# A change to a kernel

A Trainium2 kernel in Tile for eight cores. Each change is traced through the code before it is run; then its result is given, and at the end why.

## The inputs

From the reference program:

~~~python
D_MODEL = 1024
BATCH = 1
SEQ = 1024
DEPTH = 1
ATTN_WIDTH = D_MODEL // 2
ATTN_HEAD_DIM = 64
N_ATTN_HEADS = ATTN_WIDTH // ATTN_HEAD_DIM
MLSTM_WIDTH = D_MODEL - ATTN_WIDTH
N_MLSTM_HEADS = 4
MLSTM_HEAD_DIM = MLSTM_WIDTH // N_MLSTM_HEADS
MLSTM_CHUNK = 64
CONV_WIDTH = 4
DILATED_PATTERNS = ((128, 1), (512, 4), (2048, 16))
ATTN_BLOCK = 128
ATTN_SCALE = ATTN_HEAD_DIM ** -0.5
D_FF = ((8 * D_MODEL // 3 + 255) // 256) * 256
N_MOD = 6
RMS_EPS = 1e-6
IN_SPLITS = (ATTN_WIDTH, ATTN_WIDTH, ATTN_WIDTH,
             MLSTM_WIDTH, MLSTM_WIDTH, MLSTM_WIDTH,
             MLSTM_WIDTH,
             N_MLSTM_HEADS, N_MLSTM_HEADS)
IN_COLS = sum(IN_SPLITS)
kernel_name = "hymba_dilated_attn_mlstm_adaln_block"
_drawn_inputs = setup_float32
def setup_float32(seed: int = 0) -> dict:
    key = jax.random.key(0)
    ks = jax.random.split(key, 20)
    f32 = jnp.float32
    D = D_MODEL
    def nrm(k, shape, scale):
        return jax.random.normal(k, shape, f32) * scale
    b_ada = nrm(ks[15], (DEPTH, N_MOD * D), 0.02)
    gate_cols = jnp.zeros((N_MOD, D), f32).at[2].set(1.0).at[5].set(1.0).reshape(-1)
    b_ada = b_ada + gate_cols
    f_bias = jnp.linspace(3.0, 6.0, N_MLSTM_HEADS, dtype=f32)[None, :]
    return {
        "x": nrm(ks[0], (BATCH, SEQ, D), 1.0),
        "c": nrm(ks[1], (BATCH, D), 1.0),
        "g_mix": 1.0 + nrm(ks[2], (DEPTH, D), 0.02),
        "w_in": nrm(ks[3], (DEPTH, D, IN_COLS), D ** -0.5),
        "w_conv": nrm(ks[4], (DEPTH, CONV_WIDTH, 2 * MLSTM_WIDTH), CONV_WIDTH ** -0.5),
        "b_conv": nrm(ks[5], (DEPTH, 2 * MLSTM_WIDTH), 0.02),
        "b_igate": nrm(ks[6], (DEPTH, N_MLSTM_HEADS), 0.1),
        "b_fgate": f_bias + nrm(ks[7], (DEPTH, N_MLSTM_HEADS), 0.1),
        "q_norm_g": 1.0 + nrm(ks[8], (DEPTH, ATTN_HEAD_DIM), 0.02),
        "k_norm_g": 1.0 + nrm(ks[9], (DEPTH, ATTN_HEAD_DIM), 0.02),
        "mlstm_norm_g": 1.0 + nrm(ks[10], (DEPTH, MLSTM_WIDTH), 0.02),
        "w_out": nrm(ks[11], (DEPTH, D, D), D ** -0.5),
        "g_ffn": 1.0 + nrm(ks[12], (DEPTH, D), 0.02),
        "w_gate": nrm(ks[13], (DEPTH, D, D_FF), D ** -0.5),
        "w_up": nrm(ks[14], (DEPTH, D, D_FF), D ** -0.5),
        "w_down": nrm(ks[16], (DEPTH, D_FF, D), D_FF ** -0.5),
        "w_ada": nrm(ks[17], (DEPTH, D, N_MOD * D), 0.1 * D ** -0.5),
        "b_ada": b_ada,
    }
def setup_float32(seed=0):
    import zlib
    import numpy as np
    out = dict(_drawn_inputs(seed))
    spreads = {}
    factors = {'g_mix': 4.175,
     'b_conv': 55.541,
     'b_igate': 200.0,
     'q_norm_g': 8.0,
     'k_norm_g': 8.0,
     'mlstm_norm_g': 18.813,
     'g_ffn': 4.129}
    for name, (base, spread) in spreads.items():
        noise = np.random.default_rng([zlib.crc32(name.encode()), seed]).standard_normal(out[name].shape)
        drawn = base * np.exp(spread * noise) if base else spread * noise
        out[name] = __import__('jax').numpy.asarray(drawn.astype(out[name].dtype))
    for name, factor in factors.items():
        out[name] = (out[name] * factor).astype(out[name].dtype)
    return out
def setup_inputs():
    return {k: jnp.asarray(v).astype(jnp.bfloat16) for k, v in setup_float32(0).items()}
~~~

## The kernel

This version passes the check below.

~~~python
import math
import numpy as np
import ml_dtypes
from concourse import mybir, bass
from concourse.libnrt import PhysicalAddress, get_dma_mask_from_physical
from concourse.replica_groups import logical_to_physical_core_id
A8 = ("core_a", "core_b", "hbm")
RG = [list(range(8))]
BF = mybir.dt.bfloat16
F16 = mybir.dt.float16
F32 = mybir.dt.float32
ACT = mybir.ActivationFunctionType
ALU = mybir.AluOpType
AX = mybir.AxisListType
EPS = 1e-6
NEG = -1e30
def input_shard_spec():
    return {
        "w_ada": (None, A8, None),
        "c": (None, A8),
        "w_gate": (None, None, ("core_a", "core_b")),
        "w_up": (None, None, ("core_a", "core_b")),
    }
def _mult(rel):
    m = ((rel >= 0) & (rel <= 128)).astype(np.float64)
    m += (rel >= 0) & (rel <= 512) & (rel % 4 == 0)
    m += (rel >= 0) & (rel % 16 == 0)
    return m
def _constants():
    k = np.arange(128)[:, None]
    u = np.arange(1024)[None, :]
    m = _mult(u - k)
    with np.errstate(divide="ignore"):
        key_major = np.where(m > 0, np.log(m), NEG)
    query_major = np.where(_mult(k - (u - 896)) > 0, 0.0, NEG)
    ident = np.eye(128)
    cbf = np.concatenate([ident, key_major, query_major], axis=1).astype(ml_dtypes.bfloat16)
    j = np.arange(128)[None, :]
    tri = (k <= j).astype(np.float32)
    cf = np.concatenate([ident.astype(np.float32), tri], axis=1).astype(np.float32)
    late = np.where(k > j, -NEG, 0.0).astype(np.float32)
    zero, full = np.zeros((128, 128), np.float32), np.full((128, 128), -NEG, np.float32)
    mask2 = np.stack([np.concatenate([late, full], 1), np.concatenate([zero, late], 1)]).astype(np.float32)
    sel = (np.arange(8)[None, :, None] == 2 * np.arange(4)[None, None, :] + np.arange(2)[:, None, None]).astype(np.float32)
    return cbf, cf, mask2, sel
def kernel(tc, ins, outs):
    nc = tc.nc
    out = outs[0]
    cbf_np, cf_np, mask2_np, sel_np = _constants()
    cbf_d = nc.inline_tensor(cbf_np, name="cbf")
    cf_d = nc.inline_tensor(cf_np, name="cf")
    mask2_d = nc.inline_tensor(mask2_np, name="mask2")
    sel_d = nc.inline_tensor(sel_np, name="sel")
    pid = nc.partition_id()
    half = pid % 2
    head = pid // 2
    w_in = ins["w_in"][0].rearrange("(k p) c -> p k c", p=128)
    x = ins["x"][0]
    ENG = mybir.EngineType
    with (
        tc.sbuf_pool(name="w", bufs=1) as W,
        tc.sbuf_pool(name="s", bufs=1) as S,
        tc.sbuf_pool(name="t2", bufs=2) as T2,
        tc.psum_pool(name="ps", bufs=2) as PS,
        tc.manual_schedule(engines={ENG.PE, ENG.Activation, ENG.DVE, ENG.Pool}),
    ):
        def ps_one(name, shape=(128, 512), dt=F32):
            return PS.tile(list(shape), dt, name=name, tag="one", bufs=8)
        def after(load, anchor):
            tc.add_manual_dep(load.ins, anchor.ins.name, mybir.DependencyInfo(mybir.DependencyClass.Sync, mybir.DependencyReason.DATA), reason="hold back prefetch")
        c_t = S.tile([128, 1], BF, name="c_t")
        wada = W.tile([128, 6144], BF, name="wada", tag="wada")
        nc.sync.dma_start(out=wada[:, 0:2048], in_=ins["w_ada"][0][:, 0:2048])
        nc.sync.dma_start(out=c_t[:], in_=ins["c"].rearrange("o p -> p o"))
        onesf = S.tile([128, 128], F32, name="onesf")
        nc.vector.memset(onesf[:], 1.0)
        warm = S.tile([1, 2], F32, name="warm")
        nc.scalar.activation(out=warm[:, 1:2], in_=onesf[0:1, 0:1], func=ACT.Silu)
        xt = W.tile([128, 8, 1024], BF, name="xt", tag="xt")
        for b in range(4):
            nc.sync.dma_start(out=xt[:, b, :], in_=x[b * 128:(b + 1) * 128, :])
        cbf = W.tile([128, 128 + 2048], BF, name="cbf_t")
        nc.scalar.dma_start(out=cbf[:, 0:128], in_=cbf_d[:, 0:128])
        ident = cbf[:, 0:128]
        bT = cbf[:, 128:1152]
        bQ = cbf[:, 1152:2176]
        prow = S.tile([64, 128], BF, name="prow")
        nc.scalar.dma_start(out=prow[0:48, :], in_=ins["b_ada"].rearrange("o (t p) -> (o t) p", p=128))
        nc.scalar.dma_start(out=prow[48:56, :], in_=ins["g_mix"].rearrange("o (t p) -> (o t) p", p=128))
        nc.scalar.dma_start(out=prow[56:64, :], in_=ins["g_ffn"].rearrange("o (t p) -> (o t) p", p=128))
        gb = S.tile([128, 2], BF, name="gb")
        prow2 = S.tile([16, 128], BF, name="prow2")
        nc.vector.memset(prow2[:], 0.0)
        nhalf = S.tile([128, 8], F32, name="nhalf")
        nc.vector.memset(nhalf[:], -0.5)
        zrow = S.tile([128, 1], BF, name="zrow")
        nc.vector.memset(zrow[:], 0.0)
        hT = W.tile([128, 8, 1028], F16, name="hT", tag="hT")
        nc.vector.memset(hT[:, :, 0:4], 0.0)
        kraw = S.tile([128, 1028], BF, name="kraw", tag="kraw")
        nc.vector.memset(kraw[:, 0:4], 0.0)
        va1 = S.tile([128, 8, 66], BF, name="va1")
        vm1 = S.tile([128, 8, 130], BF, name="vm1")
        nc.vector.memset(va1[:, :, 64:66], 1.0)
        nc.vector.memset(vm1[:, :, 128:130], 1.0)
        kT = S.tile([66, 1024], F16, name="kT", tag="kT")
        qT = S.tile([66, 1024], F16, name="qT", tag="qT")
        identh = S.tile([128, 128], F16, name="identh")
        nc.vector.tensor_copy(out=identh[:], in_=ident)
        epsc = S.tile([128, 1], F32, name="epsc")
        nc.vector.memset(epsc[:], EPS)
        onec = S.tile([128, 128], BF, name="onec")
        nc.vector.memset(onec[:], 1.0)
        qraw = S.tile([128, 4, 132], BF, name="qraw")
        kc = S.tile([128, 1024], BF, name="kc", tag="kc")
        qc = S.tile([128, 4, 128], BF, name="qc")
        th = S.tile([128, 4, 128], F32, name="th")
        xg = S.tile([128, 2, 8], F32, name="xg")
        ssq = S.tile([128, 8, 2], F32, name="ssq")
        rsq = S.tile([128, 8, 2], F32, name="rsq")
        atk = S.tile([128, 8, 128], BF, name="atk")
        xh = W.tile([128, 8, 1024], F16, name="xh", tag="wd1")
        ss = S.tile([128, 8], F32, name="ss")
        rs = S.tile([128, 8], F32, name="rs")
        pT_all = W.tile([128, 4608], BF, name="pT_all")
        pofs = [kb * 1024 - 64 * kb * (kb - 1) for kb in range(8)]
        mx = S.tile([128, 8], F32, name="mx")
        mx2 = S.tile([128, 8], F32, name="mx2")
        mneg = S.tile([128, 8, 2], F16, name="mneg")
        catA = S.tile([128, 8, 128], BF, name="catA")
        catM = S.tile([128, 4, 2, 128], BF, name="catM")
        mods = S.tile([128, 48], F32, name="mods")
        par = S.tile([128, 64], F32, name="par")
        par2 = S.tile([128, 16], F32, name="par2")
        wi = W.tile([128, 8, 712], BF, name="wi")
        NTOK = 328
        def rsqrt_mean(dst, ssum, n, width):
            t = T2.tile([128, 8], F32, name="rsq_t", tag="rsq", bufs=4)
            nc.gpsimd.tensor_scalar(out=t[:, 0:width], in0=ssum, scalar1=1.0 / n, scalar2=EPS, op0=ALU.mult, op1=ALU.add)
            nc.gpsimd.tensor_tensor(out=dst, in0=t[:, 0:width], in1=nhalf[:, 0:width], op=ALU.pow)
        cs = S.tile([128, 1], BF, name="cs")
        nc.scalar.activation(out=cs[:], in_=c_t[:], func=ACT.Silu)
        def ada_partial(lo, hi):
            n = hi - lo
            pm = ps_one("pm", (128, n))
            for t in range(lo, hi):
                nc.tensor.matmul(pm[:, t - lo:t - lo + 1], lhsT=wada[:, t * 128:(t + 1) * 128], rhs=cs[:], start=True, stop=True)
            mp = S.tile([128, n], F32, name=f"mp{lo}")
            nc.vector.tensor_copy(out=mp[:], in_=pm[:])
            ma = S.tile([128, 8, n], F32, name=f"ma{lo}")
            with tc.collective(replica_groups=RG, shared_outs=[ma[:]], sems=1) as cc:
                (recv,) = cc.sems
                cc.remote_dma_broadcast_einops(ma[:], mp[:], remote_sem=recv, repeat="R p f -> S p R f")
                cc.wait_inc(recv, 16, acquire=[ma[:]])
            gate_t = S.tile([1, 1], F32, name=f"gate{lo}")
            return ma, nc.gpsimd.tensor_copy(out=gate_t[:], in_=mp[0:1, 0:1])
        def ada_finish(lo, hi, ma):
            nc.vector.tensor_reduce(out=mods[:, lo:hi], in_=ma[:].rearrange("p r t -> p t r"), axis=AX.X, op=ALU.add)
            nc.vector.tensor_tensor(out=mods[:, lo:hi], in0=mods[:, lo:hi], in1=par[:, lo:hi], op=ALU.add)
        maA, gateA = ada_partial(0, 16)
        pparam = ps_one("pparam", (128, 64), BF)
        nc.tensor.transpose(out=pparam[:], in_=prow[:], identity=ident[0:64, 0:64])
        nc.vector.tensor_copy(out=par[:], in_=pparam[:])
        def held(**kw):
            after(nc.sync.dma_start(**kw), gateA)
        def load_wi(lo, n, off):
            held(out=wi[:, :, lo:lo + n], in_=w_in[:, :, off if isinstance(off, slice) else bass.ds(off, n)])
        wc = ins["w_conv"][0]
        load_wi(0, 64, pid * 64)
        load_wi(64, 64, 512 + pid * 64)
        load_wi(128, 64, 1024 + pid * 64)
        load_wi(192, 128, 2560 + head * 128)
        load_wi(320, 8, slice(3584, 3592))
        held(out=gb[:, 0:1], in_=ins["b_igate"][:, bass.ds(head, 1)].to_broadcast([128, 1]))
        held(out=gb[:, 1:2], in_=ins["b_fgate"][:, bass.ds(head, 1)].to_broadcast([128, 1]))
        held(out=xt[:, 4, :], in_=x[512:640, :])
        held(out=xt[:, 5, :], in_=x[640:768, :])
        held(out=prow2[8:9, 0:64], in_=ins["q_norm_g"][:, :])
        held(out=prow2[9:10, 0:64], in_=ins["k_norm_g"][:, :])
        held(out=xt[:, 6, :], in_=x[768:896, :])
        held(out=xt[:, 7, :], in_=x[896:1024, :])
        held(out=prow2[0:4, :], in_=wc[:, bass.ds(head * 128, 128)])
        held(out=prow2[4:8, :], in_=wc[:, bass.ds(512 + head * 128, 128)])
        for a in range(2):
            held(out=prow2[10 + a:11 + a, :], in_=ins["b_conv"][:, bass.ds(512 * a + head * 128, 128)])
        load_wi(328, 128, 2048 + head * 128)
        held(out=cbf[:, 1152:2176], in_=cbf_d[:, 1152:2176])
        held(out=wada[:, 2048:6144], in_=ins["w_ada"][0][:, 2048:6144])
        cf = W.tile([128, 256], F32, name="cf_t")
        held(out=cf[:], in_=cf_d[:, :])
        identf, tri = cf[:, 0:128], cf[:, 128:256]
        held(out=cbf[:, 128:1152], in_=cbf_d[:, 128:1152])
        load_wi(456, 128, 1536 + head * 128)
        load_wi(584, 128, 3072 + head * 128)
        ng = S.tile([128, 128], BF, name="ng")
        held(out=ng[:], in_=ins["mlstm_norm_g"][:, bass.ds(head * 128, 128)].to_broadcast([128, 128]))
        mask2 = S.tile([128, 2, 128], F32, name="mask2_t")
        sel = S.tile([8, 4], F32, name="sel_t")
        held(out=sel[:], in_=sel_d[bass.ds(half, 1), :, :].rearrange("o r i -> (o r) i"))
        held(out=mask2[:], in_=mask2_d[bass.ds(half, 1), :, :].rearrange("o p (a t) -> (o p) a t", a=2))
        pts = {}
        pt2 = {}
        pws = {}
        def sq_x(b):
            if b not in (1, 3, 4, 6):
                junk = T2.tile([128, 1024], BF, name="junk", tag="junk")
                nc.scalar.activation(out=junk[:], in_=xt[:, b, :], func=ACT.Square, accum_out=ss[:, b:b + 1])
            else:
                junk = T2.tile([128, 1024], BF, name="junkv", tag="junk")
                nc.vector.tensor_tensor_reduce(out=junk[:], in0=xt[:, b, :], in1=xt[:, b, :], scale=1.0, scalar=0.0, op0=ALU.mult, op1=ALU.add, accum_out=ss[:, b:b + 1])
            rsqrt_mean(rs[:, b:b + 1], ss[:, b:b + 1], 1024, 1)
        def nrm_x(b):
            nc.vector.tensor_scalar(out=xh[:, b, :], in0=xt[:, b, :], scalar1=rs[:, b:b + 1], scalar2=None, op0=ALU.mult)
        def x_T(b):
            if b % 4 == 0:
                for j in range(4):
                    pts[j] = ps_one(f"pt{j}", (128, 2, 512), F16)
            b4 = b % 4
            for k in range(8):
                nc.tensor.transpose(out=pts[k // 2][:, k % 2, b4 * 128:(b4 + 1) * 128], in_=xh[:, b, k * 128:(k + 1) * 128], identity=identh[:])
        def ev_hT(hh):
            for k in (0, 4, 6, 1, 5, 2, 7, 3):
                src = pts[k // 2][:, k % 2, :]
                dst = hT[:, k, 4 + hh * 512:4 + hh * 512 + 512]
                if k in (4, 5, 7):
                    nc.scalar.activation(out=dst, in_=src, func=ACT.Identity, scale=sc1[:, k:k + 1], bias=mods[:, k:k + 1])
                else:
                    nc.vector.tensor_scalar(out=dst, in0=src, scalar1=sc1[:, k:k + 1], scalar2=mods[:, k:k + 1], op0=ALU.mult, op1=ALU.add)
        toks = {}
        def tp(b):
            pw = ps_one("pw", (128, NTOK))
            for n, k in enumerate((0, 4, 1, 6, 5, 2, 7, 3)):
                nc.tensor.matmul(pw[:], lhsT=hT[:, k, 4 + b * 128:132 + b * 128], rhs=wi[:, k, 0:NTOK], start=n == 0, stop=n == 7)
            for a in range(2):
                junk = T2.tile([128, 64], BF, name="sqj", tag="sqj")
                nc.scalar.activation(out=junk[:], in_=pw[:, a * 64:a * 64 + 64], func=ACT.Square, accum_out=ssq[:, b, a:a + 1])
            toks[b] = T2.tile([128, NTOK], F32, name="tok", tag="tok", bufs=3)
            nc.scalar.copy(out=toks[b][:], in_=pw[:])
            rsqrt_mean(rsq[:, b, :], ssq[:, b, :], 64, 2)
            nc.gpsimd.tensor_copy(out=va1[:, b, 0:64], in_=toks[b][:, 128:192])
            nc.gpsimd.tensor_copy(out=vm1[:, b, 0:128], in_=toks[b][:, 192:320])
        qks = {}
        def qkn(b):
            for g in range(2):
                nc.vector.tensor_scalar(out=xg[:, g, b:b + 1], in0=toks[b][:, bass.ds(320 + 4 * g + head, 1)], scalar1=gb[:, g:g + 1], scalar2=None, op0=ALU.add)
            qks[b] = T2.tile([128, 2, 64], F16, name="qk", tag="qk", bufs=4)
            nc.vector.tensor_tensor(out=qks[b][:], in0=toks[b][:, 0:128].rearrange("p (a d) -> p a d", a=2), in1=rsq[:, b, :].unsqueeze(2).to_broadcast([128, 2, 64]), op=ALU.mult)
        def qkT(b):
            if b % 4 == 0:
                pt2[0] = ps_one("pt2", (64, 2, 512), F16)
            for a in range(2):
                nc.tensor.transpose(out=pt2[0][:, a, (b % 4) * 128:(b % 4) * 128 + 128], in_=qks[b][:, a, :], identity=identh[:])
        def ev_qk(hh):
            nc.vector.tensor_scalar(out=kT[0:64, hh * 512:hh * 512 + 512], in0=pt2[0][:, 1, :], scalar1=gqk[:, 0:1], scalar2=None, op0=ALU.mult)
            nc.vector.tensor_scalar(out=qT[0:64, hh * 512:hh * 512 + 512], in0=pt2[0][:, 0, :], scalar1=par2[0:64, 8:9], scalar2=None, op0=ALU.mult)
        pks = {}
        def km(hh, lo=0, hi=8):
            if lo == 0:
                pks[hh] = ps_one("pk")
            for k in range(lo, hi):
                nc.tensor.matmul(pks[hh][:], lhsT=wi[:, k, 328:456], rhs=hT[:, k, 4 + hh * 512:516 + hh * 512], start=k == 0, stop=k == 7)
            if hi == 8:
                nc.scalar.copy(out=kraw[:, 4 + hh * 512:516 + hh * 512], in_=pks[hh][:])
        def qm(hh):
            pq = ps_one("pq", (128, 2, 132))
            for i2 in range(2):
                off = 1 + (hh * 4 + i2 * 2) * 128
                for k in range(8):
                    nc.tensor.matmul(pq[:, i2, 0:131], lhsT=wi[:, k, 456:584], rhs=hT[:, k, bass.ds(half * 128 + off, 131)], start=k == 0, stop=k == 7)
            nc.scalar.copy(out=qraw[:, 2 * hh:2 * hh + 2, 0:131], in_=pq[:, :, 0:131])
        def og(hh):
            po = ps_one("po", (128, 2, 128))
            for i2 in range(2):
                off = 4 + (hh * 4 + i2 * 2) * 128
                for k in range(8):
                    nc.tensor.matmul(po[:, i2, :], lhsT=hT[:, k, bass.ds(half * 128 + off, 128)], rhs=wi[:, k, 584:712], start=k == 0, stop=k == 7)
            nc.scalar.activation(out=th[:, 2 * hh:2 * hh + 2, :], in_=po[:], func=ACT.Tanh, scale=0.5)
        convs = {}
        def conv_silu(src, taps, row, dst, name):
            pc = ps_one("pc")
            for j in range(4):
                nc.tensor.matmul(pc[:], lhsT=dw[:, taps + j, :], rhs=src(j), start=j == 0, stop=j == 3)
            tk = T2.tile([128, 512], F32, name="tk", tag="f2k", bufs=3)
            nc.scalar.activation(out=tk[:], in_=pc[:], func=ACT.Tanh, scale=0.5, bias=hbias[:, row:row + 1])
            (nc.vector if name == "q" else nc.gpsimd).tensor_scalar(out=tk[:], in0=tk[:], scalar1=1.0, scalar2=None, op0=ALU.add)
            convs[name] = lambda: nc.vector.scalar_tensor_tensor(out=dst, in0=pc[:], scalar=par2[:, 10 + row:11 + row], in1=tk[:], op0=ALU.add, op1=ALU.mult)
        def conv_k(hh):
            conv_silu(lambda j: kraw[:, 1 + hh * 512 + j:513 + hh * 512 + j], 4, 1, kc[:, hh * 512:hh * 512 + 512], f"k{hh}")
        def conv_q():
            conv_silu(lambda j: qraw[:, :, j:j + 128], 0, 0, qc[:].rearrange("p i t -> p (i t)"), "q")
        p1s = {}
        def p1_mm(qb):
            L = (qb + 1) * 128
            p1s[qb] = []
            for n in range(0, L, 512):
                e = min(L, n + 512)
                pp = ps_one("p1")
                nc.tensor.matmul(pp[:, 0:e - n], lhsT=qT[0:64, qb * 128:(qb + 1) * 128], rhs=kT[0:64, n:e], start=True, stop=True)
                p1s[qb].append((n, e, pp))
        def p1_max(qb):
            L = (qb + 1) * 128
            for n, e, pp in p1s[qb]:
                mjunk = T2.tile([128, 512], BF, name="mjunk", tag="mjunk")
                acc = (mx if n == 0 else mx2)[:, qb:qb + 1]
                nc.vector.tensor_tensor_reduce(out=mjunk[:, 0:e - n], in0=pp[:, 0:e - n], in1=bQ[:, 1024 - L + n:1024 - L + e], scale=1.0, scalar=-3e38, op0=ALU.add, op1=ALU.max, accum_out=acc)
        def p1(qb):
            p1_mm(qb)
            p1_max(qb)
        def neg_max(g):
            gs = slice(4 * g, 4 * g + 4)
            if g == 1:
                nc.vector.tensor_tensor(out=mx[:, gs], in0=mx[:, gs], in1=mx2[:, gs], op=ALU.max)
            nc.vector.tensor_scalar(out=mneg[:, gs, 0], in0=mx[:, gs], scalar1=-1.0 / 64, scalar2=None, op0=ALU.mult)
            nc.vector.scalar_tensor_tensor(out=mneg[:, gs, 1], in0=mx[:, gs], scalar=-1.0 / 64, in1=mneg[:, gs, 0], op0=ALU.mult, op1=ALU.subtract)
        def max_T(g):
            pmt = ps_one("pmt", (66, 512), F16)
            for b4 in range(4):
                nc.tensor.transpose(out=pmt[64:66, b4 * 128:(b4 + 1) * 128], in_=mneg[:, 4 * g + b4, :], identity=identh[:])
            if g:
                nc.scalar.copy(out=qT[64:66, 512:1024], in_=pmt[64:66, :])
            else:
                nc.vector.tensor_copy(out=qT[64:66, 0:512], in_=pmt[64:66, :])
        def p2(g, kb):
            lo = max(kb * 128, g * 512)
            hi = (g + 1) * 512
            n = hi - lo
            u = lo - kb * 128
            pp = ps_one("p2")
            nc.tensor.matmul(pp[:, 0:n], lhsT=kT[:, kb * 128:(kb + 1) * 128], rhs=qT[:, lo:hi], start=True, stop=False)
            nc.tensor.matmul(pp[:, 0:n], lhsT=ident, rhs=bT[:, u:u + n], start=False, stop=True)
            nc.scalar.activation(out=pT_all[:, pofs[kb] + u:pofs[kb] + u + n], in_=pp[:, 0:n], func=ACT.Exp)
        def pv_mm(g):
            pv = ps_one("pv", (128, 4, 66))
            for b4 in range(4):
                qb = 4 * g + b4
                for kb in range(qb + 1):
                    o = pofs[kb] + (qb - kb) * 128
                    nc.tensor.matmul(pv[:, b4, 0:65], lhsT=pT_all[:, o:o + 128], rhs=va1[:, kb, 0:65], start=kb == 0, stop=kb == qb)
            rd = T2.tile([128, 4], F32, name="rd", tag="rd")
            nc.vector.reciprocal(out=rd[:], in_=pv[:, :, 64])
            nc.vector.tensor_tensor(out=atk[:, 4 * g:4 * g + 4, bass.ds(half * 64, 64)], in0=pv[:, :, 0:64], in1=rd[:].unsqueeze(2).to_broadcast([128, 4, 64]), op=ALU.mult)
        def pv_T(g):
            pat = ps_one("pat", (128, 512), BF)
            for b4 in range(4):
                nc.tensor.transpose(out=pat[:, b4 * 128:(b4 + 1) * 128], in_=atk[:, 4 * g + b4, :], identity=ident)
            nc.vector.tensor_copy(out=catA[:, 4 * g:4 * g + 4, :], in_=pat[:].rearrange("p (b t) -> p b t", b=4))
        pwarm = ps_one("pwarm")
        for _ in range(7):
            nc.tensor.matmul(pwarm[:], lhsT=wada[:, 0:128], rhs=wada[:, 0:512], start=True, stop=True)
        sq_x(0)
        sq_x(1)
        nrm_x(0)
        x_T(0)
        sq_x(2)
        sq_x(3)
        for b in range(1, 4):
            nrm_x(b)
            x_T(b)
        ada_finish(0, 16, maA)
        sc1 = S.tile([128, 8], F32, name="sc1")
        nc.vector.scalar_tensor_tensor(out=sc1[:], in0=mods[:, 8:16], scalar=1.0, in1=par[:, 48:56], op0=ALU.add, op1=ALU.mult)
        nc.gpsimd.memset(kT[64:66, :], 64.0)
        nc.gpsimd.memset(atk[:], 0.0)
        ev_hT(0)
        sq_x(4)
        sq_x(5)
        tp(0)
        nrm_x(4)
        sq_x(6)
        tp(1)
        x_T(4)
        nrm_x(5)
        sq_x(7)
        x_T(5)
        nrm_x(6)
        qkn(0)
        tp(2)
        qkT(0)
        x_T(6)
        nrm_x(7)
        qkn(1)
        x_T(7)
        ev_hT(1)
        tp(3)
        qkT(1)
        qkn(2)
        km(0)
        ppar2 = ps_one("ppar2", (128, 16), BF)
        nc.tensor.transpose(out=ppar2[:], in_=prow2[:], identity=ident[0:16, 0:16])
        nc.vector.tensor_copy(out=par2[:], in_=ppar2[:])
        hbias = S.tile([128, 2], F32, name="hbias")
        nc.vector.tensor_scalar(out=hbias[:], in0=par2[:, 10:12], scalar1=0.5, scalar2=None, op0=ALU.mult)
        gqk = S.tile([64, 1], F32, name="gqk")
        nc.vector.tensor_scalar(out=gqk[:], in0=par2[0:64, 9:10], scalar1=0.125, scalar2=None, op0=ALU.mult)
        maB, gateB = ada_partial(16, 48)
        xo = W.tile([128, 1024], BF, name="xo")
        wo = W.tile([128, 8, 1024], BF, name="wo", tag="wo")
        wgu = W.tile([128, 8, 768], BF, name="wgu")
        after(nc.sync.dma_start(out=xo[:], in_=x[bass.ds(pid * 128, 128), :]), gateB)
        after(nc.sync.dma_start(out=wo[:], in_=ins["w_out"][0].rearrange("(r p) d -> p r d", p=128)), gateB)
        wgs, wus = (ins[nm][0].rearrange("(k p) f -> p k f", p=128) for nm in ("w_gate", "w_up"))
        for dst, src, off, n in ((0, wgs, half * 384, 320), (384, wus, half * 384, 256), (320, wus, half * 384 + 256, 64), (640, wgs, 320, 64), (704, wus, 320, 64)):
            cols = slice(off, off + n) if isinstance(off, int) else bass.ds(off, n)
            after(nc.sync.dma_start(out=wgu[:, :, dst:dst + n], in_=src[:, :, cols]), gateB)
        wd = [None] * 3
        wd_src = ins["w_down"][0].rearrange("(q f) d -> f q d", q=4)
        def load_wd(j, tag, gate):
            wd[j] = W.tile([128, 8, 1024], BF, name=f"wd{j}", tag=tag)
            n = 128 if j < 2 else 64
            for h in range(2):
                f0 = h * 384 + j * 128
                after(nc.sync.dma_start(out=wd[j][0:n, h::2, :], in_=wd_src[f0:f0 + n, :, :]), gate)
                if j == 2:
                    after(nc.sync.dma_start(out=wd[j][64:128, h::2, :], in_=wd_src[320:384, :, :]), gate)
        load_wd(0, "xt", gateB)
        load_wd(1, "wd1", gateB)
        tp(4)
        qkT(2)
        qkn(3)
        qkT(3)
        ev_qk(0)
        tp(5)
        for qb in range(4):
            p1(qb)
        qkn(4)
        neg_max(0)
        nc.scalar.activation(out=warm[:, 0:1], in_=onesf[0:1, 0:1], func=ACT.Exp)
        tp(6)
        qkT(4)
        tp(7)
        qkn(5)
        max_T(0)
        qkT(5)
        km(1, 0, 2)
        p2(0, 0)
        p2(0, 1)
        qkn(6)
        qkn(7)
        gl = S.tile([128, 6, 8], F32, name="gl")
        lf, lfx = gl[:, 3, :], gl[:, 4, :]
        nc.vector.scalar_tensor_tensor(out=gl[:, 0, :], in0=xg[:, 1, :], scalar=-1.0, in1=xg[:, 1, :], op0=ALU.mult, op1=ALU.min)
        nc.scalar.activation(out=gl[:, 1, :], in_=gl[:, 0, :], func=ACT.Exp)
        nc.scalar.activation(out=gl[:, 2, :], in_=gl[:, 1, :], func=ACT.Ln, bias=1.0)
        qkT(6)
        qkT(7)
        ev_qk(1)
        p2(0, 2)
        p2(0, 3)
        dw = S.tile([128, 8, 128], BF, name="dw", tag="dw")
        for j in (4, 5, 6, 7, 0, 1, 2, 3):
            nc.gpsimd.tensor_scalar(out=dw[:, j, :], in0=ident, scalar1=par2[:, j:j + 1], scalar2=None, op0=ALU.mult)
        km(1, 2, 5)
        p1_mm(4)
        p1_mm(5)
        p1_max(4)
        nc.vector.scalar_tensor_tensor(out=lf, in0=xg[:, 1, :], scalar=0.0, in1=gl[:, 2, :], op0=ALU.min, op1=ALU.subtract)
        nc.vector.tensor_tensor_scan(out=gl[:, 5, :], data0=onesf[:, 0:8], data1=lf, initial=0.0, op0=ALU.mult, op1=ALU.add)
        nc.vector.tensor_tensor(out=lfx, in0=gl[:, 5, :], in1=lf, op=ALU.subtract)
        Rw = S.tile([8, 128], F32, name="Rw")
        E8 = S.tile([1, 8], F32, name="E8")
        nc.vector.memset(E8[:, 0:1], 0.0)
        Mrow = S.tile([8, 128], F32, name="Mrow")
        def max_rows():
            pr = ps_one("pr", (8, 128))
            nc.tensor.transpose(out=pr[:], in_=Ac[:], identity=identf)
            nc.vector.tensor_tensor_scan(out=Rw[:], data0=zrow[0:8, :].to_broadcast([8, 128]), data1=pr[:], initial=0.0, op0=ALU.max, op1=ALU.max)
        def max_blocks():
            p8 = ps_one("p8", (1, 8))
            nc.tensor.transpose(out=p8[:], in_=Rw[:, 127:128], identity=identf[0:8, 0:8])
            nc.vector.tensor_tensor_scan(out=E8[:, 1:8], data0=zrow[0:1, :].to_broadcast([1, 7]), data1=p8[:, 0:7], initial=0.0, op0=ALU.max, op1=ALU.max)
        def max_join():
            pe = ps_one("pe", (8, 1))
            nc.tensor.transpose(out=pe[:], in_=E8[:], identity=identf[0:1, 0:1])
            nc.vector.tensor_scalar(out=Mrow[:], in0=Rw[:], scalar1=pe[:], scalar2=None, op0=ALU.max)
        Mo = S.tile([128, 4, 128], F32, name="Mo")
        mc = S.tile([128, 4], F32, name="mc")
        def max_bcast():
            pMo = ps_one("pMo", (128, 4, 128))
            for i in range(4):
                nc.tensor.matmul(pMo[:, i, :], lhsT=sel[:, i:i + 1].to_broadcast([8, 128]), rhs=Mrow[:], start=True, stop=True)
            pMc = ps_one("pMc", (128, 8))
            nc.tensor.transpose(out=pMc[:], in_=Mrow[:], identity=identf[0:8, 0:8])
            nc.vector.tensor_copy(out=Mo[:], in_=pMo[:])
            nc.vector.tensor_tensor(out=mc[:].unsqueeze(2), in0=pMc[:].rearrange("p (i a) -> p i a", a=2)[:, :, bass.ds(half, 1)], in1=Fc[:].rearrange("p (i a) -> p i a", a=2)[:, :, bass.ds(half, 1)], op=ALU.add)
        DS = {}
        def decayed(j):
            i0 = j // 2
            n = 4 - i0
            p3 = ps_one("p3", (128, 4, 128))
            nc.tensor.matmul(p3[:, 0:n, :], lhsT=kc[:, j * 128:(j + 1) * 128], rhs=qc[:, i0:4, :], start=True, stop=True)
            DS[j] = S.tile([128, n, 128], BF, name=f"DS{j}")
            nc.vector.scalar_tensor_tensor(out=DS[j][:], in0=p3[:, 0:n, :], scalar=0.25 * 128 ** -0.5, in1=Dxs[j], op0=ALU.mult, op1=ALU.mult)
        hss = S.tile([128, 4], F32, name="hss")
        hrs = S.tile([128, 4], F32, name="hrs")
        hb = S.tile([128, 4, 128], BF, name="hb")
        phs = {}
        def ph_mm(g):
            ph = ps_one("ph", (128, 2, 130))
            phs[g] = ph
            for i2 in range(2):
                i = 2 * g + i2
                for j in range(2 * i + 2):
                    nc.tensor.matmul(ph[:, i2, 0:129], lhsT=DS[j][:, i - j // 2, :], rhs=vm1[:, j, 0:129], start=j == 0, stop=j == 2 * i + 1)
        dens = {}
        def ph_chain(g):
            ph = phs[g]
            nq = T2.tile([128, 2], F32, name="nq", tag="nq")
            nc.vector.tensor_copy(out=nq[:], in_=ph[:, :, 128])
            for i2 in range(2):
                junk = T2.tile([128, 128], BF, name="hj", tag="hj")
                nc.scalar.activation(out=junk[:], in_=ph[:, i2, 0:128], func=ACT.Square, accum_out=hss[:, 2 * g + i2:2 * g + i2 + 1])
            den = T2.tile([128, 2], F32, name="den", tag="den")
            nc.vector.tensor_tensor(out=den[:], in0=nq[:], in1=Eo[:, 2 * g:2 * g + 2], op=ALU.max)
            nc.vector.scalar_tensor_tensor(out=den[:], in0=nq[:], scalar=-1.0, in1=den[:], op0=ALU.mult, op1=ALU.max)
            dens[g] = den
        def ph_scale(g):
            den = dens[g]
            de2 = T2.tile([128, 2], F32, name="de2", tag="de2")
            nc.vector.scalar_tensor_tensor(out=de2[:], in0=den[:], scalar=EPS, in1=den[:], op0=ALU.mult, op1=ALU.mult)
            nc.vector.scalar_tensor_tensor(out=de2[:], in0=hss[:, 2 * g:2 * g + 2], scalar=1.0 / 128, in1=de2[:], op0=ALU.mult, op1=ALU.add)
            nc.scalar.activation(out=hrs[:, 2 * g:2 * g + 2], in_=de2[:], func=ACT.Abs_reciprocal_sqrt)
        phts = {}
        def ph_T(g):
            pht = ps_one("pht", (128, 2, 128), BF)
            for i2 in range(2):
                i = 2 * g + i2
                nc.vector.scalar_tensor_tensor(out=hb[:, i, :], in0=phs[g][:, i2, 0:128], scalar=hrs[:, i:i + 1], in1=ogn[:, i, :], op0=ALU.mult, op1=ALU.mult)
                nc.tensor.transpose(out=pht[:, i2, :], in_=hb[:, i, :], identity=ident)
            phts[g] = pht
        def ph_cat(g):
            nc.scalar.copy(out=catM[:, 2 * g:2 * g + 2, :, :], in_=phts[g][:].unsqueeze(2).to_broadcast([128, 2, 2, 128]))
        Dx_all = W.tile([128, 20, 128], F32, name="Dx_all", tag="wada")
        dofs = [0, 4, 8, 11, 14, 16, 18, 19]
        Dxs = [Dx_all[:, dofs[j]:dofs[j] + 4 - j // 2, :] for j in range(8)]
        def decay_rest(j):
            nc.scalar.activation(out=Dxs[j][:, 1:4 - j // 2, :], in_=Mo[:, j // 2 + 1:4, :], func=ACT.Exp, scale=-1.0, bias=Ac[:, j:j + 1])
        def decay_masked(j):
            nc.scalar.activation(out=Dxs[j][:, 0, :], in_=Mm[:, j % 2, j // 2, :], func=ACT.Exp, scale=-1.0, bias=Ac[:, j:j + 1])
        km(1, 5, 8)
        p1_max(5)
        p1_mm(6)
        p1_max(6)
        p1_mm(7)
        p1_max(7)
        pF = ps_one("pF", (128, 8))
        nc.tensor.matmul(pF[:], lhsT=tri, rhs=lf, start=True, stop=False)
        nc.tensor.matmul(pF[:], lhsT=onesf[:], rhs=lfx, start=False, stop=True)
        neg_max(1)
        conv_k(0)
        Fc = S.tile([128, 8], F32, name="Fc")
        nc.vector.tensor_copy(out=Fc[:], in_=pF[:])
        Ac = S.tile([128, 8], F32, name="Ac")
        nc.vector.tensor_tensor(out=Ac[:], in0=xg[:, 0, :], in1=Fc[:], op=ALU.subtract)
        qm(0)
        max_T(1)
        max_rows()
        convs["k0"]()
        qm(1)
        max_blocks()
        p2(1, 0)
        p2(1, 1)
        max_join()
        conv_q()
        p2(1, 2)
        max_bcast()
        Mm = S.tile([128, 2, 4, 128], F32, name="Mm", tag="of")
        for a in range(2):
            nc.gpsimd.tensor_tensor(out=Mm[:, a], in0=Mo[:], in1=mask2[:, a:a + 1, :].to_broadcast([128, 4, 128]), op=ALU.add)
        convs["q"]()
        conv_k(1)
        p2(1, 3)
        convs["k1"]()
        decay_rest(0)
        pv_mm(0)
        p2(1, 4)
        og(0)
        p2(1, 5)
        decay_rest(1)
        decay_masked(0)
        decay_masked(1)
        p2(1, 6)
        decayed(0)
        p2(1, 7)
        decayed(1)
        decay_rest(2)
        decay_masked(2)
        og(1)
        decay_rest(3)
        decay_masked(3)
        decayed(2)
        decayed(3)
        pv_mm(1)
        Eo = S.tile([128, 4], F32, name="Eo")
        nc.scalar.activation(out=Eo[:], in_=mc[:], func=ACT.Exp, scale=-1.0)
        for j in (4, 5):
            decay_rest(j)
            decay_masked(j)
        pv_T(0)
        pv_T(1)
        rA = S.tile([128, 8, 128], BF, name="rA", tag="kT")
        rM = S.tile([128, 8, 128], BF, name="rM", tag="qT")
        with tc.collective(replica_groups=RG, shared_outs=[rA[:], rM[:]], sems=2) as cc:
            cc.remote_dma_broadcast_einops(rA[:], catA[:], remote_sem=cc.sems[0], rearrange="R p S f -> S p R f")
            cc.wait_inc(cc.sems[0], 16, acquire=[rA[:]])
            ogn = th
            nc.gpsimd.tensor_scalar(out=ogn[:], in0=th[:], scalar1=0.5, scalar2=0.5, op0=ALU.mult, op1=ALU.add)
            nc.gpsimd.tensor_tensor(out=ogn[:], in0=ogn[:], in1=ng[:].unsqueeze(1).to_broadcast([128, 4, 128]), op=ALU.mult)
            ph_mm(0)
            for j in (6, 7):
                decay_masked(j)
            for j in (4, 5, 6, 7):
                decayed(j)
            nc.scalar.activation(out=warm[:, 0:1], in_=onesf[0:1, 0:1], func=ACT.Abs_reciprocal_sqrt)
            ph_chain(0)
            ph_scale(0)
            ph_mm(1)
            ph_chain(1)
            ph_scale(1)
            xoT = S.tile([128, 8, 128], BF, name="xoT")
            pxo = ps_one("pxo", (128, 8, 128), BF)
            for d in range(8):
                nc.tensor.transpose(out=pxo[:, d, :], in_=xo[:, d * 128:(d + 1) * 128], identity=ident)
            ph_T(0)
            ph_cat(0)
            ph_T(1)
            ph_cat(1)
            nc.scalar.copy(out=xoT[:], in_=pxo[:])
            cc.remote_dma_broadcast_einops(rM[:], catM[:].rearrange("p i a f -> p (i a) f"), remote_sem=cc.sems[1], rearrange="R p S f -> S p R f")
            cc.wait_inc(cc.sems[1], 16, acquire=[rM[:]])
        rA2 = S.tile([128, 4, 128], BF, name="rA2")
        nc.vector.tensor_tensor(out=rA2[:], in0=rA[:, 0:8:2, :], in1=rA[:, 1:8:2, :], op=ALU.add)
        ada_finish(16, 48, maB)
        sc2 = S.tile([128, 8], F32, name="sc2")
        nc.vector.scalar_tensor_tensor(out=sc2[:], in0=mods[:, 32:40], scalar=1.0, in1=par[:, 56:64], op0=ALU.add, op1=ALU.mult)
        pO = [ps_one(f"pO{n}", (128, 4, 128)) for n in range(2)]
        for d in range(8):
            for r in range(4):
                nc.tensor.matmul(pO[d // 4][:, d % 4, :], lhsT=wo[:, r, d * 128:(d + 1) * 128], rhs=rA2[:, r, :], start=r == 0 and d % 4 == 0, stop=False, skip_group_check=True)
        x1T = S.tile([128, 8, 128], F32, name="x1T")
        sqT = S.tile([128, 8, 128], BF, name="sqT")
        pss = ps_one("pss", (128, 128))
        def ssum(d):
            nc.tensor.matmul(pss[:], lhsT=onec[:], rhs=sqT[:, d, :], start=d == 0, stop=d == 7)
        for d in range(8):
            for r in range(4):
                nc.tensor.matmul(pO[d // 4][:, d % 4, :], lhsT=wo[:, 4 + r, d * 128:(d + 1) * 128], rhs=rM[:, bass.ds(half + 2 * r, 1), :].rearrange("p o f -> p (o f)"), start=False, stop=r == 3 and d % 4 == 3, skip_group_check=True)
        for d in range(8):
            nc.vector.scalar_tensor_tensor(out=x1T[:, d, :], in0=pO[d // 4][:, d % 4, :], scalar=mods[:, 16 + d:17 + d], in1=xoT[:, d, :], op0=ALU.mult, op1=ALU.add)
            nc.scalar.activation(out=sqT[:, d, :], in_=x1T[:, d, :], func=ACT.Square)
            ssum(d)
        rs2 = S.tile([128, 128], F32, name="rs2")
        nc.scalar.activation(out=rs2[:], in_=pss[:], func=ACT.Abs_reciprocal_sqrt, scale=1.0 / 1024, bias=epsc[:])
        h2 = S.tile([128, 8, 128], F16, name="h2", tag="kraw")
        hA = W.tile([128, 8 * 1024], F16, name="hA", tag="hT")
        HP = [(0, 1), (1, 2), (2, 4), (4, 6), (6, 8)]
        hAp = [hA[:, lo * 1024:hi * 1024].rearrange("p (r k t) -> p r k t", r=8, k=hi - lo) for lo, hi in HP]
        def hA_k(k, rs_):
            q = next(i for i, (lo, hi) in enumerate(HP) if lo <= k < hi)
            return hAp[q][:, rs_, k - HP[q][0], :]
        for d in range(8):
            hq = T2.tile([128, 128], F32, name="hq", tag="hq", bufs=3)
            nc.vector.scalar_tensor_tensor(out=hq[:], in0=x1T[:, d, :], scalar=sc2[:, d:d + 1], in1=rs2[:], op0=ALU.mult, op1=ALU.mult)
            nc.scalar.activation(out=h2[:, d, :], in_=hq[:], func=ACT.Identity, bias=mods[:, 24 + d:25 + d])
        with tc.collective(replica_groups=RG, shared_outs=[hA[:]], sems=len(HP)) as cc:
            for q, (lo, hi) in enumerate(HP):
                cc.remote_dma_broadcast_einops(hAp[q], h2[:, lo:hi, :], remote_sem=cc.sems[q], repeat="R p k f -> S p R k f")
            for q in range(len(HP)):
                cc.wait_inc(cc.sems[q], 16, acquire=[hAp[q]])
        gate_t = S.tile([1, 1], F32, name="gate_h2")
        gateH = nc.gpsimd.tensor_copy(out=gate_t[:], in_=h2[0:1, 7, 0:1])
        load_wd(2, "wo", gateH)
        x1 = S.tile([128, 1024], F32, name="x1", tag="x1")
        for n in range(2):
            px = ps_one("px")
            for t4 in range(4):
                nc.tensor.transpose(out=px[:, t4 * 128:(t4 + 1) * 128], in_=x1T[:, 4 * n + t4, :], identity=identf)
            nc.scalar.copy(out=x1[:, n * 512:(n + 1) * 512], in_=px[:])
        gtf = S.tile([128, 1024], F32, name="gtf")
        for n in range(2):
            pg = ps_one("pg")
            for t4 in range(4):
                t = 4 * n + t4
                nc.tensor.transpose(out=pg[:, t4 * 128:(t4 + 1) * 128], in_=mods[:, 40 + t:41 + t].to_broadcast([128, 128]), identity=identf)
            nc.scalar.copy(out=gtf[:, n * 512:(n + 1) * 512], in_=pg[:])
        nc.scalar.activation(out=warm[:, 1:2], in_=onesf[0:1, 0:1], func=ACT.Silu)
        hid_r = []
        def exchange_hid(j, hid):
            hr = S.tile([128, 8, 128], BF, name=f"hr{j}")
            with tc.collective(replica_groups=RG, shared_outs=[hr[:]], sems=1) as cc:
                (recv,) = cc.sems
                cc.remote_dma_broadcast_einops(hr[:], hid[:], remote_sem=recv, rearrange="R p S f -> S p R f")
                cc.wait_inc(recv, 16, acquire=[hr[:]])
            hid_r.append(hr)
        for j in range(2):
            hid = S.tile([128, 8, 128], BF, name=f"hid{j}", tag="hid", bufs=2)
            pp = [[ps_one(f"pgu{a}{p}") for a in range(2)] for p in range(2)]
            def gate_up(a, p, k):
                nc.tensor.matmul(pp[p][a][:], lhsT=wgu[:, k, a * 384 + j * 128:a * 384 + (j + 1) * 128], rhs=hA_k(k, slice(4 * p, 4 * p + 4)), start=k == 0, stop=k == 7)
            def hidden(p):
                sg = T2.tile([128, 512], F32, name="sg", tag="f2k", bufs=3)
                nc.scalar.activation(out=sg[:], in_=pp[p][0][:], func=ACT.Silu)
                nc.vector.tensor_tensor(out=hid[:, 4 * p:4 * p + 4, :].rearrange("p r t -> p (r t)"), in0=pp[p][1][:], in1=sg[:], op=ALU.mult)
            if j == 0:
                for k in range(8):
                    for a in range(2):
                        for p in range(2):
                            gate_up(a, p, k)
                hidden(0)
                hidden(1)
            else:
                for p in range(2):
                    for a in range(2):
                        for k in range(8):
                            gate_up(a, p, k)
                    hidden(p)
            exchange_hid(j, hid)
        hid = S.tile([128, 8, 128], BF, name="hid2", tag="kc")
        nc.gpsimd.memset(hid[64:128], 0.0)
        for p in range(3):
            pj = ps_one(f"pj{p}")
            rs_ = slice(4 * p, 4 * p + 4) if p < 2 else bass.ds(half * 4, 4)
            f0, out0 = (256, 0) if p < 2 else (640, 64)
            for k in range(8):
                nc.tensor.matmul(pj[:], lhsT=wgu[:, k, f0:f0 + 128], rhs=hA_k(k, rs_), start=k == 0, stop=k == 7)
            sg = T2.tile([128, 512], F32, name="sg", tag="f2k", bufs=3)
            nc.scalar.activation(out=sg[64:128, :], in_=pj[0:64, :], func=ACT.Silu)
            nc.vector.tensor_tensor(out=hid[out0:out0 + 64, rs_, :], in0=pj[64:128, :].rearrange("p (r t) -> p r t", r=4), in1=sg[64:128, :].rearrange("p (r t) -> p r t", r=4), op=ALU.mult)
        exchange_hid(2, hid)
        PC = [(c * 256, c * 256 + 256) for c in range(4)]
        NP = len(PC)
        pD = [ps_one(f"pD{c}", (128, hi - lo)) for c, (lo, hi) in enumerate(PC)]
        ob = S.tile([128, 1024], BF, name="ob", tag="dw")
        of = S.tile([128, 1024], F32, name="of", tag="of")
        fin_t = W.tile([128, 7, 1024], BF, name="fin_t", tag="hT")
        ov = out[0].rearrange("(r p) d -> p r d", r=8)
        def down(c, j):
            lo, hi = PC[c]
            for r in range(8):
                nc.tensor.matmul(pD[c][:], lhsT=hid_r[j][:, r, :], rhs=wd[j][:, r, lo:hi], start=j == 0 and r == 0, stop=j == 2 and r == 7)
        def finish(c):
            sl = slice(*PC[c])
            nc.vector.tensor_tensor(out=of[:, sl], in0=pD[c][:], in1=gtf[:, sl], op=ALU.mult)
            nc.vector.tensor_tensor(out=ob[:, sl], in0=of[:, sl], in1=x1[:, sl], op=ALU.add)
        with tc.collective(replica_groups=RG, shared_outs=[fin_t[:]], sems=NP) as cc:
            for c in range(2):
                for j in range(2):
                    down(c, j)
            for c in range(NP):
                if c >= 2:
                    down(c, 0)
                    down(c, 1)
                down(c, 2)
                finish(c)
            for arm in tc.SwitchCoreId([ENG.Pool, ENG.SP], n=256):
                me = arm.logical % 8
                base = arm.logical - me
                phys = [logical_to_physical_core_id(base + r, arm.node_id_4) for r in range(8)]
                masks = [get_dma_mask_from_physical(p, phys[0]) for p in phys]
                dst = PhysicalAddress.from_phys(phys[0], node_id=arm.node_id_4)
                if me == 0:
                    cc.wait_entry_barrier(synchronizes=[fin_t[:]])
                for c, (lo, hi) in enumerate(PC):
                    if me:
                        cc.remote_dma(fin_t[:, me - 1, lo:hi], ob[:, lo:hi], remote_sem=cc.sems[c], pid=dst.pnc, routing_id=dst.rid, dma_engine_mask=masks[me])
                    else:
                        nc.sync.dma_start(out=ov[:, 0, lo:hi], in_=ob[:, lo:hi])
                        cc.wait_inc(cc.sems[c], sum(m.bit_count() for m in masks[1:]), acquire=[fin_t[:, :, lo:hi]])
                        nc.sync.dma_start(out=ov[:, 1:8, lo:hi], in_=fin_t[:, :, lo:hi])
~~~

## The check

Each version is built for the chip and then run in the instruction-level simulator with its race detector on. The run must end, and the outputs must be finite and agree with the reference within bounds. A version can fail by a data race, a semaphore race, a deadlock, NaN or inf, wrong values, a read of memory that it has not written, or a refusal by the build. The simulator fills memory that was never written with NaN and refuses most reads of bytes that still belong to an earlier tile. Tile gives a tile its slot at its first write; tiles of one tag take their slots in the order in which the code first writes them, while other ready work may be reordered; a deadlock over slots is found when the kernel is built.

## Change 1, to the kernel above

~~~diff
--- before.py
+++ after.py
@@ -166,6 +166,8 @@
         def load_wi(lo, n, off):
             held(out=wi[:, :, lo:lo + n], in_=w_in[:, :, off if isinstance(off, slice) else bass.ds(off, n)])
         wc = ins["w_conv"][0]
+        for b in range(4, 8):
+            held(out=xt[:, b, :], in_=x[b * 128:(b + 1) * 128, :])
         load_wi(0, 64, pid * 64)
         load_wi(64, 64, 512 + pid * 64)
         load_wi(128, 64, 1024 + pid * 64)
@@ -173,12 +175,8 @@
         load_wi(320, 8, slice(3584, 3592))
         held(out=gb[:, 0:1], in_=ins["b_igate"][:, bass.ds(head, 1)].to_broadcast([128, 1]))
         held(out=gb[:, 1:2], in_=ins["b_fgate"][:, bass.ds(head, 1)].to_broadcast([128, 1]))
-        held(out=xt[:, 4, :], in_=x[512:640, :])
-        held(out=xt[:, 5, :], in_=x[640:768, :])
         held(out=prow2[8:9, 0:64], in_=ins["q_norm_g"][:, :])
         held(out=prow2[9:10, 0:64], in_=ins["k_norm_g"][:, :])
-        held(out=xt[:, 6, :], in_=x[768:896, :])
-        held(out=xt[:, 7, :], in_=x[896:1024, :])
         held(out=prow2[0:4, :], in_=wc[:, bass.ds(head * 128, 128)])
         held(out=prow2[4:8, :], in_=wc[:, bass.ds(512 + head * 128, 128)])
         for a in range(2):
@@ -202,7 +200,7 @@
         pt2 = {}
         pws = {}
         def sq_x(b):
-            if b not in (1, 3, 4, 6):
+            if b not in (1, 3, 7):
                 junk = T2.tile([128, 1024], BF, name="junk", tag="junk")
                 nc.scalar.activation(out=junk[:], in_=xt[:, b, :], func=ACT.Square, accum_out=ss[:, b:b + 1])
             else:
@@ -214,13 +212,13 @@
         def x_T(b):
             if b % 4 == 0:
                 for j in range(4):
-                    pts[j] = ps_one(f"pt{j}", (128, 2, 512), F16)
+                    pts[b // 4, j] = ps_one(f"pt{j}", (128, 2, 512), F16)
             b4 = b % 4
             for k in range(8):
-                nc.tensor.transpose(out=pts[k // 2][:, k % 2, b4 * 128:(b4 + 1) * 128], in_=xh[:, b, k * 128:(k + 1) * 128], identity=identh[:])
+                nc.tensor.transpose(out=pts[b // 4, k // 2][:, k % 2, b4 * 128:(b4 + 1) * 128], in_=xh[:, b, k * 128:(k + 1) * 128], identity=identh[:])
         def ev_hT(hh):
             for k in (0, 4, 6, 1, 5, 2, 7, 3):
-                src = pts[k // 2][:, k % 2, :]
+                src = pts[hh, k // 2][:, k % 2, :]
                 dst = hT[:, k, 4 + hh * 512:4 + hh * 512 + 512]
                 if k in (4, 5, 7):
                     nc.scalar.activation(out=dst, in_=src, func=ACT.Identity, scale=sc1[:, k:k + 1], bias=mods[:, k:k + 1])
@@ -356,31 +354,31 @@
         for b in range(1, 4):
             nrm_x(b)
             x_T(b)
+        sq_x(4)
+        sq_x(5)
         ada_finish(0, 16, maA)
         sc1 = S.tile([128, 8], F32, name="sc1")
         nc.vector.scalar_tensor_tensor(out=sc1[:], in0=mods[:, 8:16], scalar=1.0, in1=par[:, 48:56], op0=ALU.add, op1=ALU.mult)
         nc.gpsimd.memset(kT[64:66, :], 64.0)
         nc.gpsimd.memset(atk[:], 0.0)
+        nrm_x(4)
+        x_T(4)
         ev_hT(0)
-        sq_x(4)
-        sq_x(5)
+        sq_x(6)
+        nrm_x(5)
+        x_T(5)
+        sq_x(7)
         tp(0)
-        nrm_x(4)
-        sq_x(6)
+        nrm_x(6)
+        x_T(6)
         tp(1)
-        x_T(4)
-        nrm_x(5)
-        sq_x(7)
-        x_T(5)
-        nrm_x(6)
+        nrm_x(7)
+        x_T(7)
         qkn(0)
         tp(2)
+        ev_hT(1)
         qkT(0)
-        x_T(6)
-        nrm_x(7)
         qkn(1)
-        x_T(7)
-        ev_hT(1)
         tp(3)
         qkT(1)
         qkn(2)
~~~

### Trace

1. The diff, hunk by hunk.
   - Hunk 1 and 2: the four loads of `xt[:, 4..7, :]` move from between the gate and norm loads to ahead of `load_wi(0, 64, ...)`, as a loop over `held`. Only the issue order on the sync queue is touched.
   - Hunk 3: `sq_x` sends b = 4 and 6 to ScalarE and b = 7 to VectorE. Tag "junk" (2 slots), `ss`, `rs`, tag "rsq" (4 slots).
   - Hunk 4: `pts` is keyed by `(half, j)` in `x_T` and `ev_hT`. Tag "one" in PSUM, 8 banks.
   - Hunk 5: `sq_x(4)` and `sq_x(5)` move before `ada_finish`; `x_T(4)` moves before `ev_hT(0)`; the remaining norms, transposes, `tp`, `qkn`, `qkT` and `ev_hT(1)` are reordered. Tags "one", "junk", "rsq", "tok", "qk", and tiles `xh`, `hT`.

2. Hunks 1 and 2, loads. `held` is `after(nc.sync.dma_start(**kw), gateA)`, and both `held` and `x` exist at the new place. The loop b = 4, 5, 6, 7 gives rows 512:640, 640:768, 768:896, 896:1024, the same four slices as the removed lines. Could the gate depend on something that now waits for these loads? `gateA` is a Pool copy of `mp[0:1, 0:1]`, traced inside `ada_partial(0, 16)`. It stands before every Pool instruction from `sq_x`, so Pool's `rsqrt_mean` for blocks 4 and 5 is behind it. `mp` needs `pm`, which needs `wada[:, 0:2048]` and `cs`, both loaded without `held`. There is no path from the held loads back to the gate. The moved weight loads still precede their readers by data dependency. Closed.

3. Hunk 3, squares. `junk` and `junkv` share tag "junk" with two slots. First writes in code order: b0 ACT slot 0, b1 DVE slot 1, b2 ACT 0, b3 DVE 1, b4 ACT 0, b5 ACT 1, b6 ACT 0, b7 DVE 1. Each from b2 on takes a slot that an earlier square has released, and every earlier square stands ahead of it in the written order. No wait points forward. The operands of the two branches are unchanged: bf16 SBUF inputs, bf16 junk, fp32 `ss` column. Every b in 0..7 is squared exactly once before its `nrm_x`: 0, 1, 2, 3, then 4, 5, 6, 7 at the new places. Values do not change beyond the engine that sums.

4. Hunk 4, names. `x_T(b)` with b % 4 == 0 fills `pts[b // 4, j]` for j = 0..3, so b = 0 makes keys (0, 0..3) and b = 4 makes (1, 0..3). b = 7 writes `pts[1, k // 2]` at columns 384:512. `ev_hT(hh)` reads `pts[hh, k // 2]`. For hh = 0 those are written by x_T(0..3), for hh = 1 by x_T(4..7). With the old key j alone, x_T(4) ahead of `ev_hT(0)` would have replaced the first half's tiles; the new key prevents that. `pts` has no other reader in the printed lines: `qkT` uses `pt2` and `ph_T` uses `phts`.

5. Hunk 5, banks. Each `pt` tile is 2 x 512 fp16 = 2048 bytes, one bank. Does holding both halves exceed 8 banks? First writes of tag "one": pm 0, pparam 1, pwarm 2, pt(0,0..3) in 3..6, pt(1,0) in 7. Then pt(1,1) needs bank 0, pt(1,2) bank 1, pt(1,3) bank 2. `pm` is freed by the copy to `mp`, `pparam` by the copy to `par`, and `pwarm` has only its seven matmuls, earlier on PE. All three are free without anything from the second half. Eight banks are then held by transposes.
   - pw(0), pw(1), pw(2) and pt2 can take banks 3..6, which `ev_hT(0)` frees with its reads.
   - pw(3), pk, ppar2 and the second pm can take banks that the evictions of tp(0) to tp(2) or `ev_hT(1)` free.
   Does `ev_hT(1)` need anything later on PE than pw(3)? It needs x_T(7), which stands before tp(2) and so before tp(3). The tile count up to pt2 equals the old count: 3 + 4 + 3 + 4 + 1 = 15 either way.

6. Engine orders, looking for a cycle, since `manual_schedule` keeps PE, ACT, DVE and Pool in written order.
   - PE: x_T(0..3), x_T(4), x_T(5), tp(0), x_T(6), tp(1), x_T(7), tp(2), qkT(0), tp(3), qkT(1), km(0).
   - ACT: squares 4, 5, the ev_hT(0) share, square 6, tp(0), tp(1), tp(2) evictions, the ev_hT(1) share, tp(3).
   - DVE: nrm 1..3, ada_finish, sc1, nrm 4, ev_hT(0) share, nrm 5, square 7, nrm 6, nrm 7, qkn(0), ev_hT(1) share, qkn(1), qkn(2).
   - Pool: rsqrt 4, 5, the two memsets, rsqrt 6, 7, then the tp(0), tp(1), tp(2) shares, tp(3).
   tp(0) on PE waits for ev_hT(0), which needs x_T(0..3), `mods` and `sc1`. x_T(6) waits for nrm 6, which waits for Pool's rsqrt 6, ACT's square 6 and ACT's ev_hT(0) share: all earlier. x_T(7) waits for nrm 7, which waits for DVE's square 7 and Pool's rsqrt 7, ahead of any tp share on Pool. DVE's qkn(0) waits for Pool's tp(0) share, which waits for ACT's tp(0), which waits for PE's tp(0), whose inputs precede qkn(0) on DVE. ACT's ev_hT(1) share follows ACT's tp(2), which needs PE's tp(2) after x_T(7); x_T(7) needs nothing from ev_hT(1). No cycle.

7. Tags "tok" (3), "qk" (4) and "rsq" (4). toks 0, 1, 2 fill three slots. toks 3 reuses slot 0 after qkn(0) and Pool's copies into `va1` and `vm1`; these stand before tp(3). toks 4 waits for qkn(1), also earlier. The qk tiles keep the order b = 0..7, and qkT(0) follows qkn(0). The rsq tiles are written by Pool alone, in its own order.

8. Overlaps in shared tiles. ev_hT(1) writes `hT` columns 516:1028 while tp(3), b = 3, reads 388:516: disjoint. `km(0)` reads 4:516, written by ev_hT(0). `tp(4)` and everything later follows ev_hT(1). Could PE writing pt(1,*) collide with DVE or ACT reading pt(0,*)? The Trainium skill's PSUM page makes the collision unit bank x quadrant; banks 7, 0, 1, 2 against 3..6 do not meet. Within pt(1,3), k = 6 goes to DVE and k = 7 to ACT, two readers of one bank; that page counts reads against reads as a collision too. Tile orders same-bank accesses by two engines within one tensor, and the order needed (k = 6 then 7, with k = 2, 3 both DVE in bank pt(1,1)) adds no backward wait. That closes.

9. First reads. `sc1` and `mods[:, 0:16]` are written by ada_finish and the sc1 line before ev_hT(0). `sq_x(4)` reads only `xt`, `ss` and `nhalf`, nothing from the collective. `identh` is set early. `gb` is loaded by held DMAs before qkn(0) in code. No byte is read before its writer, and no new tile enlarges SBUF.

10. Weighing. No fault was found. The riskiest access is x_T(4)'s first write of four more banks ahead of `ev_hT(0)`. The copies `out=mp[:], in_=pm[:]` and `out=par[:], in_=pparam[:]`, with the unread `pwarm`, free banks 0 to 2, and bank 7 was never used; the key `pts[b // 4, j]` keeps the halves apart. The forecast is that the version passes.

Verdict before the run: it passes the check (chance of passing: 93 in 100).

### Result

The version passed the check.

## Why change 1 passed

A near version read memory that it had not written, or went out of bounds:

~~~text
concourse.bass_interp.WorkerFailure: Worker process crashed during simulation: 1 (exit code 1), 2 (exit code 1), 4 (exit code 1), 5 (exit code 1), 8 (exit code 1)
Worker 1 raised RuntimeError: Attempt to read data for psum tensor pt0_326 (id: 8) accessed memory that's partially uninitialized
(The other workers' errors are in this exception's `raised`, and on stderr.)
~~~

From that version to this one:

~~~diff
--- before.py
+++ after.py
@@ -213,11 +213,11 @@
             if b % 4 == 0:
                 for j in range(4):
-                    pts[j] = ps_one(f"pt{j}", (128, 2, 512), F16)
+                    pts[b // 4, j] = ps_one(f"pt{j}", (128, 2, 512), F16)
             b4 = b % 4
             for k in range(8):
-                nc.tensor.transpose(out=pts[k // 2][:, k % 2, b4 * 128:(b4 + 1) * 128], in_=xh[:, b, k * 128:(k + 1) * 128], identity=identh[:])
+                nc.tensor.transpose(out=pts[b // 4, k // 2][:, k % 2, b4 * 128:(b4 + 1) * 128], in_=xh[:, b, k * 128:(k + 1) * 128], identity=identh[:])
         def ev_hT(hh):
             for k in (0, 4, 6, 1, 5, 2, 7, 3):
-                src = pts[k // 2][:, k % 2, :]
+                src = pts[hh, k // 2][:, k % 2, :]
                 dst = hT[:, k, 4 + hh * 512:4 + hh * 512 + 512]
                 if k in (4, 5, 7):
~~~

The easiest place to break is `x_T(4)`, which now runs ahead of `ev_hT(0)`. For b = 4 it allocates four new PSUM tiles and writes only columns 0:128 of each half-row. `ev_hT(0)` must still read the four tiles filled by `x_T(0)` to `x_T(3)`. The keys `pts[b // 4, j]` and `src = pts[hh, k // 2][:, k % 2, :]` keep the two sets apart.

The near version differs only in those key lines. With `pts[j]`, `x_T(4)` rebinds the Python entry, so `ev_hT(0)` takes `pts[0][:, 0, :]` from the second set. Of its 512 columns 128 are written and 384 are not. The message names psum tensor `pt0_326` as "partially uninitialized", which fits that first read at k = 0. In the kernel before the change the single key was safe, because `x_T(4)` stood after `ev_hT(0)`.

Eight banks also suffice: the second set takes the one unused bank and those of `pm`, `pparam` and `pwarm`, whose last uses precede `x_T(4)`. The deciding rule, that a read of PSUM needs written bytes, comes from the message; the binding comes from the code.

The trace in hindsight. The forecast was right. Step 4 decided it: it saw that the old key "would have replaced the first half's tiles". The tile count of step 5 recounts correctly (3 + 4 + 4 + 3 + 1 = 15), and the engine orders of step 6 match the code.

Four slips. Step 1 puts all four `xt` loads "between the gate and norm loads"; only those of b = 4 and 5 stood there, while those of 6 and 7 stood after the norm loads. Step 2 says "The moved weight loads"; the diff moves the four `xt` loads, not the weight loads. Step 2 also counts `cs` as loaded; it is computed by an activation from `c_t`, which is what is loaded without `held`. Step 9 says `sq_x(4)` "reads only `xt`, `ss` and `nhalf`"; its `rsqrt_mean` also reads the scratch tile `t`, which the preceding Pool instruction writes. None of these changes the finding.

The pass settles, for the simulator, the doubts about slots and cycles. Whether a chip agrees was not run.

To carry over. When a producer of PSUM tiles kept in a Python dict is moved ahead of the consumer of the previous set, check that the dict key tells the sets apart, and that enough banks are free for both sets to live at once.
